# A change to a kernel

A Trainium2 kernel in raw Bass. Each change is traced through the code before it is run; then its result is given, and at the end why.

## The inputs

From the reference program:

~~~python
D_MODEL = 1024
BATCH = 1
SEQ = 512
DEPTH = 2
D_FF = 2816
N_MOD = 9
SSD_INNER = 1024
SSD_HEADDIM = 64
SSD_HEADS = SSD_INNER // SSD_HEADDIM
SSD_GROUPS = 2
SSD_STATE = 128
SSD_CONV = 5
SSD_CHUNK = 128
CONV_CH = SSD_INNER + 2 * SSD_GROUPS * SSD_STATE
MLA_HEADS = 8
QK_NOPE = 128
QK_ROPE = 64
V_DIM = 128
Q_LORA = 512
KV_LORA = 256
ATTN_WIDTH = MLA_HEADS * V_DIM
Q_BLOCK = 128
ROPE_THETA = 10000.0
IN_SPLITS = (SSD_INNER, CONV_CH, 2 * SSD_HEADS, Q_LORA, KV_LORA + QK_ROPE)
IN_COLS = sum(IN_SPLITS)
MIX_WIDTH = SSD_INNER + ATTN_WIDTH
EPS = 1e-6
kernel_name = 'hybrid_ssd_mla_macaron_encoder'
~~~

The reference program's inputs, by name, type and shape:

~~~text
x: float32 [1, 512, 1024]
c: float32 [1, 1024]
positions: int32 [1, 512]
ada_w: float32 [2, 1024, 9216]
ada_b: float32 [2, 9216]
norm_g: float32 [2, 3, 1024]
ffn_w_gate: float32 [2, 2, 1024, 2816]
ffn_w_up: float32 [2, 2, 1024, 2816]
ffn_w_down: float32 [2, 2, 2816, 1024]
w_in: float32 [2, 1024, 3424]
conv_w: float32 [2, 5, 1536]
conv_b: float32 [2, 1536]
dt_bias: float32 [2, 2, 16]
a_log: float32 [2, 2, 16]
d_skip: float32 [2, 16]
ssd_norm_g: float32 [2, 1024]
q_norm_g: float32 [2, 512]
w_q_b: float32 [2, 512, 1536]
kv_norm_g: float32 [2, 256]
w_kv_b: float32 [2, 256, 2048]
attn_norm_g: float32 [2, 1024]
w_out: float32 [2, 2048, 1024]
final_norm_g: float32 [1024]
~~~

## The kernel

This version passes the check below. Parts that the changes do not touch are left out, as marked.

~~~python
from contextlib import ExitStack
import numpy as np
import concourse.bass as bass
from concourse import mybir
F32 = mybir.dt.float32
F32R = mybir.dt.float32r
I32 = mybir.dt.int32
ACT = mybir.ActivationFunctionType
ALU = mybir.AluOpType
AXX = mybir.AxisListType.X
P = 128
DEPTH = 2
SEQ = 512
DM = 1024
DFF = 2816
KC = DM // P
FC = DFF // P
TC = SEQ // P
HEADS = 16
HD = 64
GRP = 2
NST = 128
KSZ = 5
CCH = (DM + 2 * GRP * NST) // P
MH = 8
NOPE, ROPE, VD = 128, 64, 128
QL, KVL = 512, 256
QC, KVC = QL // P, KVL // P
EPS = 1e-6
SOFT = 4 * TC
ATT_SCALE = float(NOPE + ROPE) ** -0.5
THETA = 10000.0
ITEM = 8 * P
UP_ITEMS = 2 * FC
DN_PER = 3
DN_ITEMS = KC * DN_PER
MX_ITEMS = 1 + CCH + 8 + QC + KVC + 1 + KC + 2 * 5 + KC
FF_ITEMS = UP_ITEMS + DN_ITEMS
NI = 2 * FF_ITEMS + MX_ITEMS
assert NI % 2 == 0 and FF_ITEMS % 2 == 0
TR = [0, 1] + list(range(4, CCH))
I_DT, I_CONV, I_Z = 0, 1, 1 + CCH
I_QA = I_Z + 8
I_KV = I_QA + QC
I_KR = I_KV + KVC
I_OS = I_KR + 1
I_MLA = I_OS + KC
I_OA = I_MLA + 10
P_CW = 0
P_CB = P_CW + CCH * KSZ
P_NG = P_CB + CCH
P_SG = P_NG + 3 * KC
P_QG = P_SG + KC
P_KG = P_QG + QC
P_AG = P_KG + KVC
P_AB = P_AG + KC
P_DB = P_AB + 72
P_AL = P_DB + 2 * HEADS
P_DS = P_AL + 2 * HEADS
NPAR = P_DS + HEADS
DVE_STEPS = 171
ADA_Q = 24
PRO_ANGLES = 12
TWO_PI = 2 * np.pi
# ... lines 65 to 67 left out
ROUND = 1.5 * 2.0 ** 23
PI_IN = 3.1415925
class Signal:
    def __init__(self, sem, per, first=0):
        self.sem, self.per, self.first = sem, per, first
    def at(self, layer, n):
        return layer * self.per + (self.first + n)
class Chain:
    def __init__(self, eng, sig, layer):
        self.eng, self.sig, self.layer, self.n = eng, sig, layer, 0
    def __call__(self, ins):
        ins.then_inc(self.sig.sem, 1)
        self.n += 1
        self.eng.wait_ge(self.sig.sem, self.sig.at(self.layer, self.n))
def build_trunk(nc, xT, cT, pos, invf, consts, params, finalg, w_up, w_dn, w_mx, w_ada, out):
# ... lines 83 to 85 left out
    def at(name, shape, dt, off):
        return nc.alloc_sbuf_tensor_at(name, shape, dt, offset=off)
    def sb(name, shape, dt=F32):
        size = 4
        for d in shape[1:]:
            size *= d
        off = top[0]
        top[0] += -(-size // 32) * 32
        return at(name, shape, dt, off)
    x = sb("x_res", [P, KC, SEQ])
    H0 = top[0]
    hH = sb("h_hi", [P, KC, SEQ], F32R)
    hL = sb("h_lo", [P, KC, SEQ], F32R)
# ... lines 99 to 105 left out
    par = sb("par", [P, NPAR])
# ... lines 107 to 114 left out
    stat = sb("norm_stat", [P, 2, 2, TC])
# ... lines 116 to 119 left out
    K = 1024
# ... lines 121 to 127 left out
    rawq = at("q_kv_raw", [P, 7, SEQ], F32, R0)
# ... lines 129 to 158 left out
    krH = at("kr_hi", [P, SEQ], F32R, R0 + 40 * K)
# ... lines 160 to 172 left out
    lsq = at("lora_sq", [P, 6, SEQ], F32, A0)
# ... lines 174 to 181 left out
    ps = ctx.enter_context(nc.psum_tensor("banks", [P, 8, SEQ], F32))
    cs_dram = nc.dram_tensor("cs_rows_dram", (2, HEADS, SEQ), F32, kind="Internal").ap()
    def sem(name, per=0, first=0):
        return Signal(ctx.enter_context(nc.semaphore(name)), per, first)
    go = sem("go")
    passed = {e: sem(f"passed_{e}") for e in ("gp", "dve", "pe")}
# ... lines 188 to 190 left out
    w_used = sem("w_used", NI, 2)
# ... lines 192 to 224 left out
    z_ev = sem("z_done", 2 * TC)
    q_ev = sem("q_raw_done", 7)
# ... lines 227 to 237 left out
    st_up = sem("state_done", 6)
# ... lines 239 to 247 left out
    off_rd = sem("y_off_read", TC)
# ... lines 249 to 256 left out
    y_f = sem("y_feat_done", 2 * TC)
    y_hi = sem("y_hi_done", 2 * TC)
    y_lo = sem("y_lo_done", 2 * TC)
    l_sq = sem("lora_sq_done", 6)
    l_sum = sem("lora_sum", 2)
    l_ms = sem("lora_ms", 2)
    l_rs = sem("lora_rstd", 2)
    l_row = sem("lora_row", 2)
# ... lines 265 to 303 left out
    def rows(ap):
        return ap.rearrange("a p n -> p (a n)")
    def per_head(tile, d, c):
        col = (d * TC + c) * HEADS
        return tile[:, col:col + HEADS].unsqueeze(2).to_broadcast([P, HEADS, HD])
    def heads(t):
        return t.rearrange("p (h n) -> p h n", n=HD)
    @block.sync
    def _(sp):
        sp.dma_start(cin[:, :], cT).then_inc(c_land.sem, 16)
        sp.dma_start(cst[:, :, :], consts).then_inc(pos_land.sem, 16)
        def ada_piece(group, k, m, wait):
            sp.wait_ge(ada_done.sem, wait)
            sp.wait_ge(go.sem, 1)
            src = w_ada[bass.ds(group * ADA_Q + (k * 3 + m), 1), :, :]
            sp.dma_start(ada_in[:, m, :], rows(src)).then_inc(ada_land[m].sem, 16)
# ... lines 320 to 331 left out
        with sp.Fori(0, DEPTH) as l:
            sp.wait_ge(x_new.sem, x_new.at(l, 0))
            sp.wait_ge(go.sem, 1)
            sp.dma_start(par[:, :], rows(params[bass.ds(l, 1), :, :])).then_inc(par_land.sem, 16)
            def item(n, src):
                sp.wait_ge(w_lo.sem, w_lo.at(l, n - 1))
                sp.wait_ge(go.sem, 1)
                slot = n % 2 if isinstance(n, int) else item.slot
                sp.dma_start(raw[slot][:, :], rows(src)).then_inc(w_land[slot].sem, 16)
            def ffn(j, first):
                up = l * (2 * UP_ITEMS) + j * UP_ITEMS
                dn = l * (2 * DN_ITEMS) + j * DN_ITEMS
                def up_items(i):
                    for q in range(4):
                        item.slot = q % 2
                        item(i * 4 + (first + q), w_up[bass.ds(up + i * 4 + q, 1), :, :])
# ... lines 348 to 374 left out
    def _(gp):
# ... lines 376 to 385 left out
        with gp.Fori(0, DEPTH) as l:
            def lo(n, slot):
                gp.wait_ge(w_hi.sem, w_hi.at(l, n + 1))
                gp.tensor_tensor(wL[slot][:, :], raw[slot][:, :], wH[slot][:, :],
                                 ALU.subtract).then_inc(w_lo.sem, 1)
            def zero(n_mod, n_x):
                gp.wait_ge(mod_sum.sem, mod_sum.at(l, n_mod))
                if n_x is not None:
                    gp.wait_ge(x_new.sem, x_new.at(l, n_x))
                gp.sem_inc(passed["gp"].sem, 1)
                gp.memset(acc[:, :, :], 0.0).then_inc(acc_zero.sem, 1)
# ... lines 397 to 409 left out
                    for q in range(2):
                        lo(i * 2 + (first + UP_ITEMS + 2 + q), q)
            ffn(0, 0)
            f = FF_ITEMS
            lo(f, 0)
            lo(f + 1, 1)
            with gp.Fori(1, (I_QA + 5) // 2) as i:
                for q in range(2):
                    lo(i * 2 + (f + q), q)
            def skip(c):
                gain = par[:, P_DS:P_DS + HEADS].unsqueeze(2).to_broadcast([P, HEADS, HD])
                gp.tensor_tensor(heads(xw[:, :]), heads(xtok[:, c, :]), gain,
                                 ALU.mult).then_inc(skip_x.sem, 1)
            def y_lo_part(c):
                for b in range(2):
                    gp.wait_ge(y_hi.sem, y_hi.at(l, 2 * c + b + 1))
                    put = (slice(None), slice(4 * b, 4 * b + 4), slice(c * P, (c + 1) * P))
                    gp.tensor_tensor(hL[put], yt[:, :, :], hH[put],
                                     ALU.subtract).then_inc(y_lo.sem, 1)
            gp.wait_ge(st_mm.sem, st_mm.at(l, 6))
            skip(0)
            lo(f + I_QA + 5, (I_QA + 5) % 2)
            lo(f + I_QA + 6, (I_QA + 6) % 2)
            for c in range(1, TC):
                gp.wait_ge(yd_mm.sem, yd_mm.at(l, 2 * c))
                skip(c)
                for d in range(2):
                    gp.tensor_tensor(heads(xdt[:, d, :]), heads(xtok[:, c, :]),
                                     per_head(dtt, d, c), ALU.mult).then_inc(x_dt.sem, 1)
                if c == 1:
                    lo(f + I_OS, I_OS % 2)
                    lo(f + I_OS + 1, (I_OS + 1) % 2)
                y_lo_part(c - 1)
            y_lo_part(TC - 1)
            gp.sem_inc(passed["gp"].sem, 1)
            with gp.Fori(I_OS // 2 + 1, I_MLA // 2 + 3) as i:
                for q in range(2):
                    lo(i * 2 + (f + q), q)
            def square_heads(hg):
                for h in range(4 * hg, 4 * hg + 4):
                    gp.wait_ge(o_ev.sem, o_ev.at(l, h + 1))
                    first = asum if h == 0 else asq
                    gp.tensor_tensor(first[:, :], ofm[:, h, :], ofm[:, h, :],
                                     ALU.mult).then_inc(a_sq.sem, 1)
                    gp.wait_ge(a_sq.sem, a_sq.at(l, h + 1))
                    if h:
                        gp.tensor_tensor(asum[:, :], asum[:, :], asq[:, :],
                                         ALU.add).then_inc(a_add.sem, 1)
                        gp.wait_ge(a_add.sem, a_add.at(l, h))
# ... lines 459 to 463 left out
            gp.sem_inc(passed["gp"].sem, 1)
# ... lines 465 to 469 left out
    def _(act):
# ... lines 471 to 476 left out
        with act.Fori(0, DEPTH) as l:
            def hi(n, slot, nth):
                act.wait_ge(w_land[slot].sem, w_land[slot].at(l, nth * 16))
                act.wait_ge(w_used.sem, w_used.at(l, n - 1))
                act.activation(wH[slot][:, :], raw[slot][:, :], ACT.Copy).then_inc(w_hi.sem, 1)
            def root(dst, src, inverse, n, done):
                act.wait_ge(inverse.sem, inverse.at(l, n))
                act.activation(dst, src, ACT.Sqrt).then_inc(done.sem, 1)
            def norm(n):
                root(stat[:, 0, 1, :], stat[:, 0, 0, :], ms_done, n + 1, rstd_done)
                for c in range(KC):
                    act.wait_ge(u_done.sem, u_done.at(l, n * KC + c + 1))
                    act.activation(hH[:, c, :], sq[:, c, :], ACT.Identity,
                                   bias=mod[:, n, 0, c:c + 1]).then_inc(h_hi.sem, 1)
            def ffn(j, first):
# ... lines 492 to 494 left out
                with act.Fori(0, FC // 2) as i:
                    for s in range(2):
                        n, nth = i * 4 + (first + 2 * s + 2), i * 2 + (first // 2 + s + 2)
                        hi(n, 0, nth)
                        act.wait_ge(w_used.sem, w_used.at(l, i * 4 + (first + 2 * s + 1)))
                        act.activation(sg[:, s, :], ps[:, s, :], ACT.Silu).then_inc(sg_done.sem, 1)
                        hi(i * 4 + (first + 2 * s + 3), 1, nth)
                        act.wait_ge(prod_done.sem, prod_done.at(l, i * 2 + (FC * j + s + 1)))
                        act.wait_ge(go.sem, 1)
                        act.activation(ffH[:, bass.ds(i * 2 + s, 1), :].rearrange("p a n -> p (a n)"),
                                       prod[s][:, :], ACT.Copy).then_inc(ff_hi.sem, 1)
                with act.Fori(0, DN_ITEMS // 2 - 1) as i:
                    for q in range(2):
                        hi(i * 2 + (first + UP_ITEMS + 2 + q), q, i + ((first + UP_ITEMS) // 2 + 2))
            ffn(0, 0)
            issued = [0]
            def ahead(n):
                while issued[0] <= n:
                    m = FF_ITEMS + issued[0]
                    hi(m, m % 2, m // 2 + 1)
                    issued[0] += 1
            def used(n):
                ahead(n + 1)
                act.wait_ge(w_used.sem, w_used.at(l, FF_ITEMS + n + 1))
            ahead(1)
            norm(1)
            used(I_DT)
            act.activation(dtf[:, :], ps[0:2 * HEADS, 4, :], ACT.Copy).then_inc(dt_cp.sem, 1)
            for s in range(CCH + 2):
                if s < CCH:
# ... lines 525 to 541 left out
                if s - 2 in TR:
# ... lines 543 to 546 left out
                    act.activation(dst, ps[:, 2 + c % 2, :].rearrange("p (t n) -> p t n", t=TC),
                                   ACT.Copy).then_inc(tev.sem, 1)
            ahead(I_Z + 1)
            act.wait_ge(cs_cp.sem, cs_cp.at(l, 1))
# ... lines 551 to 553 left out
            act.wait_ge(cs_out.sem, cs_out.at(l, 32))
            def load_rows(c, d):
                if c:
                    act.wait_ge(yd_mm.sem, yd_mm.at(l, 2 * c - 1 + d))
                src = cs_dram[d:d + 1, :, c * P:(c + 1) * P].to_broadcast([P, HEADS, P])
                act.dma_start(dec[:, d, :, :], src).then_inc(r_land[d].sem, 16)
            def decay_exp(c, d):
                act.wait_ge(d_dif.sem, d_dif.at(l, 2 * c + d + 1))
                act.activation(dec[:, d, :, :], dec[:, d, :, :], ACT.Exp).then_inc(d_ex.sem, 1)
            for d in range(2):
                load_rows(0, d)
            for z in range(2):
                used(I_Z + 4 * z + 1)
                used(I_Z + 4 * z + 3)
                for t in range(TC):
                    act.activation(zs[:, t, z * SEQ:(z + 1) * SEQ], ps[:, 4 + t, :],
                                   ACT.Silu).then_inc(z_ev.sem, 1)
            for d in range(2):
                decay_exp(0, d)
            for q in range(7):
                if q == 5:
                    ahead(I_QA + q + 1)
                    load_rows(1, 0)
                used(I_QA + q)
                act.activation(rawq[:, q, :], ps[:, 2 + q % 2, :], ACT.Copy).then_inc(q_ev.sem, 1)
            ahead(I_OS + 1)
            for c in range(TC):
                if c + 1 < TC:
                    decay_exp(c + 1, 0)
                    load_rows(c + 1, 1)
                if c == TC - 2:
                    for q in range(6):
                        act.activation(lsq[:, q, :], rawq[:, q, :], ACT.Square
                                       ).then_inc(l_sq.sem, 1)
                act.wait_ge(y_raw.sem, y_raw.at(l, c + 1))
                for g in range(GRP):
                    act.activation(yt2[:, g * SEQ:(g + 1) * SEQ], yb[:, g * SEQ:(g + 1) * SEQ],
                                   ACT.Square, accum_out=ssq[:, g:g + 1]).then_inc(y_sq.sem, 1)
                if c + 1 < TC:
                    decay_exp(c + 1, 1)
                root(ssq[:, 4:6], ssq[:, 2:4], y_ms, c + 1, y_rs)
                if c + 2 < TC:
                    load_rows(c + 2, 0)
                if c == TC - 1:
                    for q in range(2):
                        root(stat[:, q, 1, :], stat[:, q, 0, :], l_ms, q + 1, l_rs)
                for b in range(2):
                    act.wait_ge(y_f.sem, y_f.at(l, 2 * c + b + 1))
                    act.activation(hH[:, 4 * b:4 * b + 4, c * P:(c + 1) * P], yt[:, :, :],
                                   ACT.Copy).then_inc(y_hi.sem, 1)
            def rope(r, src, dst, item):
                if r:
                    act.wait_ge(rp_lo.sem, rp_lo.at(l, r))
                act.activation(rt[0][:, :], src, ACT.Copy).then_inc(rp_in.sem, 1)
                ahead(item)
                act.wait_ge(rp_out.sem, rp_out.at(l, r + 1))
                act.activation(dst, rt[0][:, :], ACT.Copy).then_inc(rp_hi.sem, 1)
            for c in range(6):
                if c % 2 == 0:
                    ahead(I_OS + 2 + c // 2)
                act.wait_ge(l_u.sem, l_u.at(l, c + 1))
                dst = qaH[:, c, :] if c < QC else ckH[:, c - QC, :]
                act.activation(dst, rawq[:, c, :], ACT.Copy).then_inc(l_hi.sem, 1)
            ahead(I_OS + 5)
            act.wait_ge(l_lo.sem, l_lo.at(l, 6))
            rope(0, rawq[:, 6, :], krH[:, :], I_OS + 6)
            for hg in range(2):
                i0 = I_MLA + 5 * hg
                used(i0)
                for h in range(4):
                    act.activation(kH[:, h, :], ps[:, h, :], ACT.Copy).then_inc(k_hi.sem, 1)
                used(i0 + 1)
                for t in range(TC):
                    act.activation(vH[:, t, :], ps[:, 4 + t, :], ACT.Copy).then_inc(v_hi.sem, 1)
                used(i0 + 2)
                for p in range(2):
                    rope(1 + 2 * hg + p, ps[:, p, :], qrH[:, p, :], i0 + 3)
                for p in range(2):
                    used(i0 + 3 + p)
                    for h in range(2):
                        act.activation(qnH[:, 2 * p + h, :], ps[:, 3 + 2 * p + h, :],
                                       ACT.Copy).then_inc(qn_hi.sem, 1)
                ahead(i0 + 6)
                for s in range(SOFT + 4):
                    n = SOFT * hg + s
                    if s > 3 and (s - 3) % TC == 0:
                        h = (n - 3) // TC - 1
                        act.wait_ge(o_mm.sem, o_mm.at(l, h + 1))
                        act.activation(ofm[:, h, :], ps[:, 2, :], ACT.Copy).then_inc(o_ev.sem, 1)
                    if 3 <= s < SOFT + 3:
                        m = n - 3
                        t = m % TC
                        act.wait_ge(p_tr.sem, p_tr.at(l, m + 1))
                        act.activation(ptH[:, :, t * P:(t + 1) * P],
                                       ps[:, 6 + m % 2, :].rearrange("p (k n) -> p k n", k=TC),
                                       ACT.Copy).then_inc(p_hi.sem, 1)
                    if s < SOFT:
                        act.wait_ge(s_mx.sem, s_mx.at(l, n + 1))
# ... lines 652 to 657 left out
            for c in range(MH):
                act.wait_ge(a_u.sem, a_u.at(l, c + 1))
                act.activation(hH[:, c, :], ofm[:, c, :], ACT.Copy).then_inc(a_hi.sem, 1)
            ahead(MX_ITEMS - 1)
            ffn(1, FF_ITEMS + MX_ITEMS)
        act.wait_ge(f_ms.sem, 1)
        act.activation(stat[:, 0, 1, :], stat[:, 0, 0, :], ACT.Sqrt).then_inc(f_rs.sem, 1)
    @block.vector
    def _(dve):
# ... lines 667 to 670 left out
        def pro(ins):
            ins.then_inc(p_step.sem, 1)
            steps[0] += 1
            dve.wait_ge(p_step.sem, steps[0])
        dve.wait_ge(csil_done.sem, 1)
        dve.wait_ge(acc_zero.sem, 1)
        def ada_piece(m, scalar, landed, own, piece=ada_in):
            for sig, n in (landed, own):
                dve.wait_ge(sig.sem, n)
            dve.scalar_tensor_tensor(acc[:, m, :], piece[:, m, :], scalar, acc[:, m, :],
                                     ALU.mult, ALU.add).then_inc(ada_done.sem, 1)
# ... lines 682 to 703 left out
        with dve.Fori(0, DEPTH) as l:
            do = Chain(dve, v_step, l)
            def modulation(g):
                dve.wait_ge(mod_sum.sem, mod_sum.at(l, g + 1))
                flat = mod[:, g, :, :].rearrange("p a c -> p (a c)")
                do(dve.tensor_tensor(flat, ps[:, 7, 0:ADA_Q],
                                     par[:, P_AB + g * ADA_Q:P_AB + (g + 1) * ADA_Q], ALU.add))
                do(dve.scalar_tensor_tensor(mod[:, g, 1, :], mod[:, g, 1, :], 1.0,
                                            par[:, P_NG + g * KC:P_NG + (g + 1) * KC],
                                            ALU.add, ALU.mult))
                if g != 1:
                    do(dve.tensor_scalar(mod[:, g, 2, :], mod[:, g, 2, :], 0.5, None, ALU.mult))
            def mean(which, bank, n, done):
                dst = stat[:, which, 0, :]
                do(dve.tensor_scalar(dst, ps[:, bank, 0:TC], 1.0 / n, EPS, ALU.mult, ALU.add))
                dve.reciprocal(dst, dst).then_inc(done.sem, 1)
# ... lines 720 to 723 left out
                def lo(c):
                    dve.wait_ge(h_hi.sem, h_hi.at(l, n * KC + c + 1))
                    dve.scalar_tensor_tensor(hL[:, c, :], sq[:, c, :], mod[:, n, 0, c:c + 1],
                                             hH[:, c, :], ALU.add, ALU.subtract
                                             ).then_inc(h_lo.sem, 1)
# ... lines 729 to 734 left out
            def residual(d, gate, bank):
                dst = x[:, bass.ds(d, 1), :].rearrange("p a n -> p (a n)")
                dve.scalar_tensor_tensor(dst, ps[:, bank, :], gate, dst,
                                         ALU.mult, ALU.add).then_inc(x_new.sem, 1)
            def square(d, n, new):
                src = x[:, bass.ds(d, 1), :].rearrange("p a n -> p (a n)")
                dve.wait_ge(x_new.sem, x_new.at(l, new))
                dve.wait_ge(sq_add.sem, sq_add.at(l, d + n * KC))
                dve.tensor_tensor(ms[:, :], src, src, ALU.mult).then_inc(sq_mul.sem, 1)
                dve.wait_ge(sq_mul.sem, sq_mul.at(l, d + (n * KC + 1)))
                dve.tensor_tensor(sqs[:, :], sqs[:, :], ms[:, :], ALU.add).then_inc(sq_add.sem, 1)
# ... lines 746 to 799 left out
            def halves(t):
                return t.rearrange("p (d t h) -> p d t h", d=2, t=TC)
            dtv, adv, xrv = halves(dtt), halves(adt), halves(sxr)
            def softplus_start():
                dve.wait_ge(dt_tr.sem, dt_tr.at(l, 1))
                for d in range(2):
                    src = ps[:, 5, 0:P].rearrange("p (t d h) -> p d t h", d=2, t=TC)[:, d, :, :]
                    bias = par[:, P_DB + d * HEADS:P_DB + (d + 1) * HEADS]
                    do(dve.tensor_tensor(xrv[:, d, :, :], src,
                                         bias.unsqueeze(1).to_broadcast([P, TC, HEADS]), ALU.add))
                dve.scalar_tensor_tensor(sab, sxr, -1.0, sxr, ALU.mult, ALU.max).then_inc(d_abs.sem, 1)
# ... lines 811 to 863 left out
            def weighted(d, c, n):
                if n:
                    dve.wait_ge(st_mm.sem, st_mm.at(l, n))
                dve.tensor_tensor(heads(xw[:, :]), heads(xtok[:, c, :]), per_head(uu, d, c),
                                  ALU.mult).then_inc(u_w.sem, 1)
            def bank2(b):
                return ps[:, b:b + 2, :].rearrange("p b n -> p (b n)")
            def add_state(dst, src, d, c, n):
                dve.wait_ge(st_mm.sem, st_mm.at(l, n + 1))
                if src is None:
                    dve.tensor_copy(dst, bank2(0)).then_inc(st_up.sem, 1)
                    return
                do(dve.tensor_tensor(heads(dst), heads(src), per_head(cdec, d, c), ALU.mult))
                dve.tensor_tensor(dst, dst, bank2(0), ALU.add).then_inc(st_up.sem, 1)
            for n, c in enumerate((3, 2, 1)):
                weighted(1, c, n)
                add_state(sbk[:, c - 1, :], sbk[:, c, :] if n else None, 1, c, n)
            def differences(c, d):
                dve.wait_ge(r_land[d].sem, r_land[d].at(l, 16 * (c + 1)))
                col = (d * TC + c) * HEADS
                at_s = sxr[:, col:col + HEADS].unsqueeze(2).to_broadcast([P, HEADS, P])
                do(dve.tensor_tensor(dec[:, d, :, :], dec[:, d, :, :], at_s, ALU.subtract))
                dve.tensor_scalar(dec[:, d, :, :], dec[:, d, :, :], 0.0, None,
                                  ALU.min).then_inc(d_dif.sem, 1)
            def masked(c, d):
                dve.wait_ge(d_ex.sem, d_ex.at(l, 2 * c + d + 1))
                view = dec[:, d, :, :].rearrange("p (g h) n -> p g h n", g=GRP)
                cb = cbm[:, d, c, :, :].unsqueeze(2).to_broadcast([P, GRP, HEADS // GRP, P])
                dve.tensor_tensor(view, view, cb, ALU.mult).then_inc(m_ok.sem, 1)
# ... lines 893 to 904 left out
            def off_parts(c):
# ... lines 906 to 914 left out
                if len(dirs) == 2:
                    ins = dve.tensor_tensor(yt2[:, :], yt2[:, :], yb[:, :], ALU.add)
                ins.then_inc(off_rd.sem, 1)
                dve.wait_ge(off_rd.sem, off_rd.at(l, c + 1))
            def y_features(c, b):
                dve.wait_ge(y_tr.sem, y_tr.at(l, 2 * c + b + 1))
                if 2 * c + b:
                    dve.wait_ge(y_lo.sem, y_lo.at(l, 2 * c + b))
                gain = par[:, P_SG + 4 * b:P_SG + 4 * b + 4].unsqueeze(2).to_broadcast([P, 4, P])
                dve.tensor_tensor(yt[:, :, :], ps[:, 6 + b, :].rearrange("p (k n) -> p k n", k=4),
                                  gain, ALU.mult).then_inc(y_f.sem, 1)
            differences(1, 0)
            for c in range(TC):
# ... lines 928 to 932 left out
                if c + 1 < TC:
                    masked(c + 1, 0)
                    differences(c + 1, 1)
                dve.wait_ge(y_sq.sem, y_sq.at(l, 2 * c + 2))
                do(dve.tensor_scalar(ssq[:, 2:4], ssq[:, 0:2], 1.0 / SEQ, EPS, ALU.mult, ALU.add))
                dve.reciprocal(ssq[:, 2:4], ssq[:, 2:4]).then_inc(y_ms.sem, 1)
                if c + 1 == TC:
                    dve.wait_ge(l_sum.sem, l_sum.at(l, 1))
                    mean(0, 4, QL, l_ms)
                    dve.wait_ge(l_sum.sem, l_sum.at(l, 2))
                    mean(1, 5, KVL, l_ms)
                dve.wait_ge(y_rs.sem, y_rs.at(l, c + 1))
                for g in range(GRP):
                    half = yb[:, g * SEQ:(g + 1) * SEQ]
                    dve.tensor_scalar(half, half, ssq[:, 4 + g:5 + g], None,
                                      ALU.mult).then_inc(y_nm.sem, 1)
                if c + 1 < TC:
                    masked(c + 1, 1)
                y_features(c, 0)
                if c + 2 < TC:
                    differences(c + 2, 0)
                y_features(c, 1)
            def mix_residual(first, d, bank):
                dve.wait_ge(w_used.sem, w_used.at(l, f + first + d + 1))
                dve.scalar_tensor_tensor(x[:, d, :], ps[:, bank + d % 2, :], mod[:, 1, 2, d:d + 1],
                                         x[:, d, :], ALU.mult, ALU.add).then_inc(x_new.sem, 1)
            def scaled(src, gain, row, n, sig_u, sig_hi, sig_lo, dsts, count):
                def lo(c):
                    dve.wait_ge(sig_hi.sem, sig_hi.at(l, c + 1))
                    h, lo_ = dsts(c)
                    dve.tensor_tensor(lo_, src[:, c, :], h, ALU.subtract).then_inc(sig_lo.sem, 1)
                for c in range(n, n + count):
                    dve.scalar_tensor_tensor(src[:, c, :], src[:, c, :], gain(c), row,
                                             ALU.mult, ALU.mult).then_inc(sig_u.sem, 1)
                    if c > n:
                        lo(c - 1)
                lo(n + count - 1)
            def rope(r, dstH, dstL):
                dve.wait_ge(rp_mm.sem, rp_mm.at(l, r + 1))
                if r:
                    dve.wait_ge(rp_lo.sem, rp_lo.at(l, r))
                do(dve.tensor_tensor(rt[1][:, :], ps[:, 2, :], sinT[:, :], ALU.mult))
                do(dve.tensor_tensor(rt[0][:, :], rt[0][:, :], cosT[:, :], ALU.mult))
                dve.tensor_tensor(rt[0][:, :], rt[0][:, :], rt[1][:, :],
                                  ALU.add).then_inc(rp_out.sem, 1)
                dve.wait_ge(rp_hi.sem, rp_hi.at(l, r + 1))
                dve.tensor_tensor(dstL, rt[0][:, :], dstH, ALU.subtract).then_inc(rp_lo.sem, 1)
            for d in range(KC):
                mix_residual(I_OS, d, 6)
                if d < 2:
                    dve.wait_ge(l_row.sem, l_row.at(l, 1))
                    scaled(rawq, lambda c: par[:, P_QG + c:P_QG + c + 1], ps[:, 4, :], 2 * d,
                           l_u, l_hi, l_lo, lambda c: (qaH[:, c, :], qaL[:, c, :]), 2)
                if d == 2:
                    dve.wait_ge(l_row.sem, l_row.at(l, 2))
                    scaled(rawq, lambda c: par[:, P_KG + c - QC:P_KG + c - QC + 1], ps[:, 5, :], QC,
                           l_u, l_hi, l_lo, lambda c: (ckH[:, c - QC, :], ckL[:, c - QC, :]), KVC)
                if d == 4:
                    rope(0, krH[:, :], krL[:, :])
            for hg in range(2):
                for h in range(4):
                    dve.wait_ge(k_hi.sem, k_hi.at(l, 4 * hg + h + 1))
                    dve.tensor_tensor(kL[:, h, :], ps[:, h, :], kH[:, h, :],
                                      ALU.subtract).then_inc(k_lo.sem, 1)
# ... lines 997 to 1045 left out
        dve.wait_ge(p_step.sem, PRO_ANGLES + 1)
        dve.reciprocal(stat[:, 0, 0, :], stat[:, 0, 0, :]).then_inc(f_ms.sem, 1)
        dve.wait_ge(f_row.sem, 1)
        for c in range(KC):
# ... lines 1050 to 1052 left out
    def _(pe):
        pe.sem_inc(w_used.sem, 2)
        pe.wait_ge(pos_land.sem, 64)
        def three(dst, aH, aL, bH, bL, first, last):
            pe.matmul(dst, aH, bH, start=first, stop=False)
            pe.matmul(dst, aH, bL, start=False, stop=False)
            return pe.matmul(dst, aL, bH, start=False, stop=last)
        def token_sums(bank, srcs):
            for t in range(TC):
                for k, src in enumerate(srcs):
                    last = pe.matmul(ps[:, bank, t:t + 1], src[:, t * P:(t + 1) * P], ones[:, 0:1],
                                     start=(k == 0), stop=(k == len(srcs) - 1))
            return last
        def token_row(bank, which):
            for t in range(TC):
                last = pe.matmul(ps[:, bank, t * P:(t + 1) * P],
                                 stat[:, which, 1, t:t + 1].to_broadcast([P, P]), ident,
                                 start=True, stop=True)
            return last
        with pe.Fori(0, DEPTH) as l:
            def mod_vectors(g):
                pe.wait_ge(ada_done.sem, ada_done.at(l, ADA_Q * g))
                for q in range(3 * KC):
                    m, c = divmod(q, KC)
                    last = pe.matmul(ps[:, 7, q:q + 1], acc[:, m, c * P:(c + 1) * P],
                                     ones[:, 0:1], start=True, stop=True)
                last.then_inc(mod_sum.sem, 1)
            def sum_squares(n):
                pe.wait_ge(sq_add.sem, sq_add.at(l, n * KC))
                token_sums(6, [sqs[:, :]]).then_inc(n_sum.sem, 1)
                pe.wait_ge(rstd_done.sem, rstd_done.at(l, n + 1))
                token_row(6, 0).then_inc(n_row.sem, 1)
            def blocks(dst, slot, n, rhsH, rhsL, k0=0, last=KC, width=P, off=0,
                       arrive=None):
                for b in range(n):
                    if arrive is not None:
                        pe.wait_ge(arrive[0].sem, arrive[0].at(l, arrive[1] + b + 1))
                    w = slice(b * width + off, b * width + off + P)
                    k = k0 + b
                    end = three(dst, wH[slot][:, w], wL[slot][:, w], rhsH[:, k, :], rhsL[:, k, :],
                                k == 0, k == last - 1)
                return end
# ... lines 1095 to 1122 left out
            def ready(n):
                pe.wait_ge(w_lo.sem, w_lo.at(l, f + n + 1))
                return n % 2
# ... lines 1126 to 1128 left out
            for k in range(KC):
                pe.wait_ge(h_lo.sem, h_lo.at(l, KC + k + 1))
                w = slice(k * 2 * HEADS, (k + 1) * 2 * HEADS)
                last = three(ps[0:2 * HEADS, 4, :], wH[slot][:, w], wL[slot][:, w],
                             hH[:, k, :], hL[:, k, :], k == 0, k == KC - 1)
            last.then_inc(w_used.sem, 1)
            for s in range(CCH + 2):
                if s < CCH:
                    if s >= 2:
                        pe.wait_ge(conv.sem, conv.at(l, s - 1))
                    slot = ready(I_CONV + s)
                    blocks(ps[:, s % 2, :], slot, KC, hH, hL).then_inc(w_used.sem, 1)
                if s == 0:
                    pe.wait_ge(dt_cp.sem, dt_cp.at(l, 1))
# ... lines 1143 to 1178 left out
            last.then_inc(cb_mm.sem, 1)
            def state(c, n):
                pe.wait_ge(u_w.sem, u_w.at(l, n + 1))
                for g in range(GRP):
                    last = pe.matmul(ps[:, g, :], btok[:, c, g * NST:(g + 1) * NST],
                                     xw[:, g * SEQ:(g + 1) * SEQ], start=True, stop=True)
                last.then_inc(st_mm.sem, 1)
            pe.wait_ge(cs_cp.sem, cs_cp.at(l, 1))
            for z in range(2):
                if z:
                    pe.wait_ge(z_ev.sem, z_ev.at(l, TC))
                for q in range(4):
                    slot = ready(I_Z + 4 * z + q)
                    for t in range(TC):
                        tok = slice(t * P, (t + 1) * P)
                        for b in range(2):
                            k = 2 * q + b
                            w = slice(b * SEQ, (b + 1) * SEQ)
                            last = three(ps[:, 4 + t, :], hH[:, k, tok], hL[:, k, tok],
                                         wH[slot][:, w], wL[slot][:, w], k == 0, k == KC - 1)
                    last.then_inc(w_used.sem, 1)
                    n = 4 * z + q - 2
                    if n in (0, 2, 4):
                        if n:
                            pe.wait_ge(st_up.sem, st_up.at(l, n // 2))
                        state(3 - n // 2, n // 2)
            def off_diagonal(c):
                tok = slice(c * P, (c + 1) * P)
                if c:
                    pe.wait_ge(off_rd.sem, off_rd.at(l, c))
                for d in range(2):
                    if c == (TC - 1 if d else 0):
                        continue
                    src = sbk[:, c, :] if d else sf[c - 1][:, :]
                    for g in range(GRP):
                        last = pe.matmul(ps[:, 2 + 2 * d + g, :], cfm[:, g, tok],
                                         src[:, g * SEQ:(g + 1) * SEQ], start=True, stop=True)
                last.then_inc(off_mm.sem, 1)
                if c:
                    pe.wait_ge(part_rd.sem, part_rd.at(l, c))
                pe.wait_ge(skip_x.sem, skip_x.at(l, c + 1))
                for g in range(GRP):
                    pe.matmul(ps[:, g, :], ident, xw[:, g * SEQ:(g + 1) * SEQ],
                              start=True, stop=False)
            def diagonal(c, d):
                pe.wait_ge(x_dt.sem, x_dt.at(l, 2 * c + d + 1))
                pe.wait_ge(m_ok.sem, m_ok.at(l, 2 * c + d + 1))
                for h in range(HEADS):
                    g, col = divmod(h * HD, SEQ)
                    last = pe.matmul(ps[:, g, col:col + HD], dec[:, d, h, :],
                                     xdt[:, d, h * HD:(h + 1) * HD],
                                     start=False, stop=(h % 8 == 7 and d == 1))
                last.then_inc(yd_mm.sem, 1)
            def transposed(c):
                pe.wait_ge(y_nm.sem, y_nm.at(l, 2 * c + 2))
                if c:
                    pe.wait_ge(y_f.sem, y_f.at(l, 2 * c))
                for b in range(2):
                    for k in range(4):
                        col = (4 * b + k) * P
                        last = pe.transpose(ps[:, 6 + b, k * P:(k + 1) * P], yb[:, col:col + P],
                                            ident)
                    last.then_inc(y_tr.sem, 1)
            pe.wait_ge(cb_ok.sem, cb_ok.at(l, 1))
            for q in range(7):
                if q >= 2:
                    pe.wait_ge(q_ev.sem, q_ev.at(l, q - 1))
                slot = ready(I_QA + q)
                blocks(ps[:, 2 + q % 2, :], slot, KC, hH, hL).then_inc(w_used.sem, 1)
                if q < 3:
                    pe.wait_ge(st_up.sem, st_up.at(l, 3 + q))
                    state(q, 3 + q)
                if q == 4:
                    pe.wait_ge(st_up.sem, st_up.at(l, 6))
                    pe.wait_ge(z_ev.sem, z_ev.at(l, 2 * TC))
                    off_diagonal(0)
                    diagonal(0, 0)
                    diagonal(0, 1)
            pe.wait_ge(q_ev.sem, q_ev.at(l, 7))
            for c in range(TC):
                if c + 1 < TC:
                    off_diagonal(c + 1)
                    diagonal(c + 1, 0)
                    transposed(c)
                    diagonal(c + 1, 1)
                else:
                    pe.wait_ge(l_sq.sem, l_sq.at(l, 6))
                    token_sums(4, [lsq[:, q, :] for q in range(QC)]).then_inc(l_sum.sem, 1)
                    token_sums(5, [lsq[:, QC + q, :] for q in range(KVC)]).then_inc(l_sum.sem, 1)
                    transposed(c)
                    for q in range(2):
                        pe.wait_ge(l_rs.sem, l_rs.at(l, q + 1))
                        token_row(4 + q, q).then_inc(l_row.sem, 1)
            def rotate(r):
                pe.wait_ge(rp_in.sem, rp_in.at(l, r + 1))
                pe.matmul(ps[:, 2, :], perm, rt[0][:, :], start=True, stop=True
                          ).then_inc(rp_mm.sem, 1)
            def out_half(first, new, bank, arrive=None):
                for d in range(KC):
                    pe.wait_ge(x_new.sem, x_new.at(l, new + d - 1))
                    slot = ready(first + d)
                    blocks(ps[:, bank + d % 2, :], slot, KC, hH, hL,
                           arrive=None if d else arrive).then_inc(w_used.sem, 1)
                    if first == I_OS and d == 4:
                        rotate(0)
            pe.wait_ge(y_lo.sem, y_lo.at(l, 2 * TC))
            out_half(I_OS, KC, 6)
            pe.wait_ge(l_lo.sem, l_lo.at(l, 6))
            pe.wait_ge(rp_lo.sem, rp_lo.at(l, 1))
            for hg in range(2):
# ... lines 1289 to 1293 left out
                for h in range(4):
                    for k in range(KVC):
                        w = slice((k * 4 + h) * P, (k * 4 + h + 1) * P)
                        last = three(ps[:, h, :], wH[slot][:, w], wL[slot][:, w],
                                     ckH[:, k, :], ckL[:, k, :], k == 0, k == KVC - 1)
                last.then_inc(w_used.sem, 1)
                slot = ready(i0 + 1)
                if hg == 0:
                    pe.wait_ge(x_new.sem, x_new.at(l, 2 * KC))
                for t in range(TC):
                    tok = slice(t * P, (t + 1) * P)
                    for k in range(KVC):
                        w = slice(k * SEQ, (k + 1) * SEQ)
                        last = three(ps[:, 4 + t, :], ckH[:, k, tok], ckL[:, k, tok],
                                     wH[slot][:, w], wL[slot][:, w], k == 0, k == KVC - 1)
                last.then_inc(w_used.sem, 1)
                pe.wait_ge(k_lo.sem, k_lo.at(l, 4 * hg + 4))
                slot = ready(i0 + 2)
                for p in range(2):
                    last = blocks(ps[:, p, :], slot, QC, qaH, qaL, last=QC, width=2 * P, off=p * P)
                last.then_inc(w_used.sem, 1)
                for p in range(2):
                    rotate(1 + 2 * hg + p)
                    pe.wait_ge(rp_out.sem, rp_out.at(l, 2 + 2 * hg + p))
                pe.wait_ge(v_lo.sem, v_lo.at(l, 4 * hg + 4))
                for p in range(2):
                    slot = ready(i0 + 3 + p)
                    for h in range(2):
                        last = blocks(ps[:, 3 + 2 * p + h, :], slot, QC, qaH, qaL, last=QC,
                                      width=2 * P, off=h * P)
                    last.then_inc(w_used.sem, 1)
                pe.wait_ge(rp_lo.sem, rp_lo.at(l, 3 + 2 * hg))
                pe.wait_ge(qn_lo.sem, qn_lo.at(l, 4 * hg + 4))
# ... lines 1327 to 1358 left out
            pe.wait_ge(a_add.sem, a_add.at(l, MH - 1))
            token_sums(6, [asum[:, :]]).then_inc(a_sum.sem, 1)
            pe.wait_ge(a_rs.sem, a_rs.at(l, 1))
            token_row(6, 0).then_inc(a_row.sem, 1)
            out_half(I_OA, 2 * KC, 4, (a_lo, 0))
            ffn(1, FF_ITEMS + MX_ITEMS)
# ... lines 1365 to 1368 left out
def chunks(v, n):
    return np.swapaxes(v.reshape(v.shape[:-1] + (n, P)), -1, -2)
def blocks_of(w, cols):
    w = w[:, cols]
    return np.transpose(w.reshape(-1, P, w.shape[1]), (1, 0, 2)).reshape(P, -1)
def padded(a):
    out = np.zeros((P, ITEM), a.dtype)
    out[:, :a.shape[1]] = a
    return out
def up_items(g, u):
    out = []
    for f in range(FC):
        for w in (g, u):
            out.append(blocks_of(w, slice(f * P, (f + 1) * P)))
    return out
def down_items(w):
    out = []
    for d in range(KC):
        b = blocks_of(w, slice(d * P, (d + 1) * P))
        out += [padded(b[:, q * ITEM:(q + 1) * ITEM]) for q in range(DN_PER)]
    return out
# ... lines 1390 to 1421 left out
def kernel(**inputs):
# ... lines 1423 to 1429 left out
        first = m % ROPE < ROPE // 2
# ... lines 1431 to 1435 left out
    def wide(v):
        return np.broadcast_to(v.reshape(1, -1), (P, v.size))
# ... lines 1438 to 1466 left out
    args = [nc.dram_tensor(n, v.shape, mybir.dt.from_np(v.dtype), kind="ExternalInput").ap()
            for n, v in arrays.items()]
    out = nc.dram_tensor("out", (P, KC, SEQ), F32, kind="ExternalOutput").ap()
# ... lines 1470 to 1474 left out
~~~

## The check

Each version is built for the chip and then run in the instruction-level simulator with its race detector on. The run must end, and the outputs must be finite and agree with the reference within bounds. A version can fail by a data race, a semaphore race, a deadlock, NaN or inf, wrong values, a read of memory that it has not written, or a refusal by the build. The simulator fills memory that was never written with NaN and refuses most reads of bytes that still belong to an earlier tile.

## Change 1, to the kernel above

~~~diff
--- before.py
+++ after.py
@@ -413,7 +413,7 @@
             f = FF_ITEMS
             lo(f, 0)
             lo(f + 1, 1)
-            with gp.Fori(1, (I_QA + 5) // 2) as i:
+            with gp.Fori(1, (I_QA + 3) // 2) as i:
                 for q in range(2):
                     lo(i * 2 + (f + q), q)
             def skip(c):
@@ -428,8 +428,8 @@
                                      ALU.subtract).then_inc(y_lo.sem, 1)
             gp.wait_ge(st_mm.sem, st_mm.at(l, 6))
             skip(0)
-            lo(f + I_QA + 5, (I_QA + 5) % 2)
-            lo(f + I_QA + 6, (I_QA + 6) % 2)
+            for q in range(3, 5):
+                lo(f + I_QA + q, (I_QA + q) % 2)
             for c in range(1, TC):
                 gp.wait_ge(yd_mm.sem, yd_mm.at(l, 2 * c))
                 skip(c)
@@ -437,8 +437,8 @@
                     gp.tensor_tensor(heads(xdt[:, d, :]), heads(xtok[:, c, :]),
                                      per_head(dtt, d, c), ALU.mult).then_inc(x_dt.sem, 1)
                 if c == 1:
-                    lo(f + I_OS, I_OS % 2)
-                    lo(f + I_OS + 1, (I_OS + 1) % 2)
+                    for n in range(I_QA + 5, I_OS + 2):
+                        lo(f + n, n % 2)
                 y_lo_part(c - 1)
             y_lo_part(TC - 1)
             gp.sem_inc(passed["gp"].sem, 1)
@@ -570,13 +570,12 @@
                                    ACT.Silu).then_inc(z_ev.sem, 1)
             for d in range(2):
                 decay_exp(0, d)
-            for q in range(7):
-                if q == 5:
-                    ahead(I_QA + q + 1)
-                    load_rows(1, 0)
+            def raw_out(q):
                 used(I_QA + q)
                 act.activation(rawq[:, q, :], ps[:, 2 + q % 2, :], ACT.Copy).then_inc(q_ev.sem, 1)
-            ahead(I_OS + 1)
+            for q in range(3):
+                raw_out(q)
+            load_rows(1, 0)
             for c in range(TC):
                 if c + 1 < TC:
                     decay_exp(c + 1, 0)
@@ -589,9 +588,17 @@
                 for g in range(GRP):
                     act.activation(yt2[:, g * SEQ:(g + 1) * SEQ], yb[:, g * SEQ:(g + 1) * SEQ],
                                    ACT.Square, accum_out=ssq[:, g:g + 1]).then_inc(y_sq.sem, 1)
+                if c == 0:
+                    raw_out(3)
                 if c + 1 < TC:
                     decay_exp(c + 1, 1)
+                if c == 0:
+                    raw_out(4)
                 root(ssq[:, 4:6], ssq[:, 2:4], y_ms, c + 1, y_rs)
+                if c == 0:
+                    raw_out(5)
+                    raw_out(6)
+                    ahead(I_OS + 1)
                 if c + 2 < TC:
                     load_rows(c + 2, 0)
                 if c == TC - 1:
@@ -1248,7 +1255,7 @@
                 if q < 3:
                     pe.wait_ge(st_up.sem, st_up.at(l, 3 + q))
                     state(q, 3 + q)
-                if q == 4:
+                if q == 2:
                     pe.wait_ge(st_up.sem, st_up.at(l, 6))
                     pe.wait_ge(z_ev.sem, z_ev.at(l, 2 * TC))
                     off_diagonal(0)
~~~

### Trace

1. The diff, hunk by hunk.
- gp loop: `Fori(1, (I_QA + 5) // 2)` becomes `(I_QA + 3) // 2`. Touches raw, wH, wL, `w_hi`, `w_lo`.
- gp after `skip(0)`: two `lo` calls become `q` 3 and 4.
- gp at `c == 1`: two `lo` calls become `range(I_QA + 5, I_OS + 2)`.
- act: the loop of seven copies becomes `raw_out(q)` for 0 to 2, then `load_rows(1, 0)`. Touches rawq, banks 2 and 3, `q_ev`, `r_land[0]`.
- act at `c == 0`: `raw_out` 3 to 6 are spread through the trip, then `ahead(I_OS + 1)`.
- pe: `off_diagonal(0)`, `diagonal(0, 0)` and `diagonal(0, 1)` move from `q == 4` to `q == 2`. Touches banks 0, 1, 4, 5.

2. Constants: CCH = 12, I_Z = 13, I_QA = 21, I_KV = 25, I_KR = 27, I_OS = 28, I_MLA = 36. The q/kv items are 21 to 27.

3. Does gp still produce each low part once, in order? `Fori(1, 12)` gives items 2..23. Then `q` 3, 4 give 24, 25. At `c == 1`, `range(26, 30)` gives 26..29. The later `Fori(15, 21)` starts at 30. FF_ITEMS is even, so `n % 2` matches the slot `q` of the loops (24 in slot 0, 25 in slot 1). The sequence has neither gap nor repeat, and `w_hi.at(l, n + 1)` counts stay correct.

4. Does act still produce each high part in order? `used(n)` calls `ahead(n + 1)`, and `issued` is a Python counter, so order is forced. `raw_out(0)`..`raw_out(2)` issue 22, 23, 24. `raw_out(3)`..`raw_out(6)` issue 25, 26, 27, 28. `ahead(29)` issues 29, whose `hi` waits `w_used.at(l, n - 1)`; with first = 2 this means item 27 has been used, which `raw_out(6)` has just awaited. Nothing is requested before its predecessor in the slot is consumed.

5. Can pe reach the early diagonals? At q = 2 it needs `ready(23)`: gp lo(23) is in the loop's last trip and hi(23) comes in `raw_out(1)`. `state(2, 5)` brings `st_mm` to 6. gp, past its loop, meets `st_mm.at(l, 6)` and runs `skip(0)`. gp does not need item 24 before this. pe then waits `st_up` 6, `z_ev` 8 and `skip_x` 1. All z copies precede `raw_out(0)` on act; the DVE lines holding the forward states and chunk 0 masks are left out (893 to 904), but `decay_exp(0, d)` still precedes the q copies. These waits can be met.

6. Does `state` share banks with the diagonals? Both use banks 0 and 1. All six states are issued by q = 2, and `pe.wait_ge(st_up.sem, st_up.at(l, 6))` stands before `off_diagonal(0)`, so DVE has read the last state. The identity matmuls open banks 0, 1 with `start=True`, and the diagonals accumulate. The Trainium skill's PSUM page says a start clears its own bank only; q = 3..6 write banks 3, 2, 3, 2, so they clear no bits of banks 0 and 1.

7. Is act's first trip a cycle? Order: decay_exp(1,0), load_rows(1,1), `y_raw` 1, squares, raw_out(3), decay_exp(1,1), raw_out(4), root, raw_out(5), raw_out(6), ahead(29), load_rows(2,0).
- load_rows(1,0) needs `yd_mm` 1, decay_exp(1,0) needs `d_dif` 3 from `differences(1, 0)`, and load_rows(1,1) needs `yd_mm` 2. pe's chunk 0 diagonals supply both counts before q = 3.
- `y_raw` comes from left-out lines 928 to 932; the chunk 0 PSUM results are issued already.
- raw_out(3): pe q = 3 needs `q_ev` 2 and w_lo of 24. hi(24) was issued in raw_out(2), and gp does lo(24) directly after `skip(0)`.
- decay_exp(1,1) needs `d_dif` 4: DVE does `masked(1, 0)` with `d_ex` 3 and `differences(1, 1)` with `r_land[1]` at 32, both already supplied by act.

8. raw_out(4): pe q = 4 needs `q_ev` 3 and item 25. hi(25) is issued in raw_out(3); gp then runs lo(25). hi(26) is issued before act waits for item 25 use; its predecessor 24 is used. root needs `y_ms` 1, which needs only `y_sq` 2. raw_out(5): pe q = 5 needs lo(26), which gp reaches after `yd_mm` 2, `skip(1)` and two xdt products. Could those block? `yd_mm` 2 stands before q = 3 on pe, so no. raw_out(6) follows with lo(27), hi(27) coming from raw_out(5). Then lo(28), lo(29) have hi(28), hi(29). The chain runs forward.

9. Does gp at `y_lo_part(0)` block a needed item? It waits `y_hi`, behind act's `y_f`, DVE `y_features`, and pe `transposed(0)`. pe leaves the q loop with `q_ev` 7, runs `off_diagonal(1)` (`skip_x` 2, issued before lo(26)), `diagonal(1, 0)` (`x_dt` 3, `m_ok` 3), then `transposed(0)`, whose `y_nm` follows root. load_rows(2,0) needs `yd_mm` 3, from `diagonal(1, 0)`. No item after 29 is needed before chunk 3 ends. The cycle suspected here does not exist.

10. PSUM overlap between raw copies and off-diagonal terms: `off_diagonal(0)` skips d = 0 (`c == (TC - 1 if d else 0)`), so it writes banks 4, 5. Banks 2, 3 are first taken by `off_diagonal(1)`, after `pe.wait_ge(q_ev.sem, q_ev.at(l, 7))`. Inside the q loop, pe's write at q waits `q_ev` q - 1, thus the copy of q - 2 from the same bank. Bank 3 under act and bank 2 under pe are different banks. DVE reading y from banks 0, 1 and 4, 5 meets neither.

11. SBUF lifetimes. Item 24 still reads hH, hL while DVE and act write yb, yt2. Could those share bytes with hH, hL? The declarations are left out, but previously items 26 and 27 read all of hH, hL beside the same unordered writes, which would show the same overlap. The intended rewrite of hH is `y_hi`, after raw_out(6) on act, which awaits item 27 use; hL follows `y_hi`. rawq slices 3 to 6 land later but still before the `lsq` squares at `c == TC - 2`: act waits `yd_mm` 3 in load_rows(2,0) before them, and pe raises it behind `q_ev` 7; token sums wait on `l_sq`. DVE's later reads of rawq pass through signals act sends much later. Slice 6 is read by `rope` on act.

12. dec reuse: load_rows(1,0) waits `yd_mm` 1, so pe has finished reading `dec[:, 0]`; load_rows(1,1) waits `yd_mm` 2. `skip(1)` overwrites xw after `yd_mm` 2, past the identity matmuls reading it. xdt is rewritten after the same wait.

13. Sync-side loads: `item` waits w_lo of an earlier item in number order; the mixer sequence is left out but its numbering is unchanged. `hi` takes `m // 2 + 1` landings per slot, which matches sequential issue. No semaphore gains a second incrementing engine, and the count of each per layer is unchanged.

14. Weighing: no fault was found. The riskiest new access is pe's bank 2/3 projection for q = 3..6 after chunk 0 output started, with copies interleaved in act's chunk 0 trip; `q_ev.at(l, q - 1)` and the final `q_ev.at(l, 7)` close it. The remaining risk is a wait in the left-out DVE lines. The forecast is that the version passes.

Verdict before the run: it passes the check (chance of passing: 90 in 100).

### Result

The version passed the check.

## Why change 1 passed

A near version failed with a data race:

~~~text
RaceCondition: Single-core race (core 0)
READ(h_hi_50) without proper synchronization with prior op WRITE(h_hi_50) which is Activation instruction #225, but this READ is only synchronized with Activation instructions through #224.
Prior Instruction I-1862 : ACT Activation wait:S[y_feat_done]>=R[Activation_tmp_1800] out=[dt.float32r@h_hi_50_set+2048:[[4096, 128], [512, 4], [1, 128]]] in=[dt.float32@y_feat_91_set:[[512, 128], [1, 512]], 0, 1, 0] func=ActivationFunctionType.Copy  update:S[y_hi_done]++1
[cut]
~~~

From that version to this one (the hunks that bear on the fault; 11 others are left out):

~~~diff
--- before.py
+++ after.py
@@ -588,11 +589,20 @@
                     act.activation(yt2[:, g * SEQ:(g + 1) * SEQ], yb[:, g * SEQ:(g + 1) * SEQ],
                                    ACT.Square, accum_out=ssq[:, g:g + 1]).then_inc(y_sq.sem, 1)
-                if c + 1 < TC:
-                    raw_out(3 + c, 5)
+                if c == 0:
+                    raw_out(3)
                 if c + 1 < TC:
                     decay_exp(c + 1, 1)
+                if c == 0:
+                    raw_out(4)
                 root(ssq[:, 4:6], ssq[:, 2:4], y_ms, c + 1, y_rs)
+                if c == 0:
+                    raw_out(5)
+                    raw_out(6)
+                    ahead(I_OS + 1)
                 if c + 2 < TC:
                     load_rows(c + 2, 0)
+                if c == TC - 1:
+                    for q in range(2):
+                        root(stat[:, q, 1, :], stat[:, q, 0, :], l_ms, q + 1, l_rs)
                 for b in range(2):
                     act.wait_ge(y_f.sem, y_f.at(l, 2 * c + b + 1))
@@ -1242,23 +1248,20 @@
                     last.then_inc(y_tr.sem, 1)
             pe.wait_ge(cb_ok.sem, cb_ok.at(l, 1))
-            for q in range(3):
+            for q in range(7):
                 if q >= 2:
                     pe.wait_ge(q_ev.sem, q_ev.at(l, q - 1))
                 slot = ready(I_QA + q)
                 blocks(ps[:, 2 + q % 2, :], slot, KC, hH, hL).then_inc(w_used.sem, 1)
-                pe.wait_ge(st_up.sem, st_up.at(l, 3 + q))
-                state(q, 3 + q)
-            pe.wait_ge(st_up.sem, st_up.at(l, 6))
-            pe.wait_ge(z_ev.sem, z_ev.at(l, 2 * TC))
-            off_diagonal(0)
-            for d in range(2):
-                diagonal(0, d)
-            pe.wait_ge(q_ev.sem, q_ev.at(l, 3))
+                if q < 3:
+                    pe.wait_ge(st_up.sem, st_up.at(l, 3 + q))
+                    state(q, 3 + q)
+                if q == 2:
+                    pe.wait_ge(st_up.sem, st_up.at(l, 6))
+                    pe.wait_ge(z_ev.sem, z_ev.at(l, 2 * TC))
+                    off_diagonal(0)
+                    diagonal(0, 0)
+                    diagonal(0, 1)
+            pe.wait_ge(q_ev.sem, q_ev.at(l, 7))
             for c in range(TC):
-                pe.wait_ge(off_rd.sem, off_rd.at(l, c + 1))
-                if c:
-                    pe.wait_ge(q_ev.sem, q_ev.at(l, 3 + c))
-                slot = ready(I_QA + 3 + c)
-                blocks(ps[:, 5, :], slot, KC, hH, hL).then_inc(w_used.sem, 1)
                 if c + 1 < TC:
                     off_diagonal(c + 1)
~~~

The easiest break was the reuse of `hH` and `hL`. The q and kv projections of items 21 to 27 read every token column of them, and each chunk's y features then overwrite them. In the passing version act calls `raw_out(5)` and `raw_out(6)` under `if c == 0`, before the chunk 0 copies into `hH`. `raw_out(6)` runs `used(27)`, a wait on `w_used`, so all seven projections have finished. On pe, `pe.wait_ge(q_ev.sem, q_ev.at(l, 7))` also stands before `transposed(0)`, which `y_f` depends on. gp writes `hL` only after `y_hi`.

The near version issued `raw_out(3 + c, 5)` one per chunk but the last, and pe did `slot = ready(I_QA + 3 + c)` and `blocks(ps[:, 5, :], ...)` inside the chunk loop. Act had then awaited only item 24 before chunk 0's copies. The message's write starts at element 2048 = 4 * 512 with 4 chunks of 128 columns, which is `hH[:, 4:8, 0:128]`, chunk 0 with b = 1. The reader is not named. Likely it is pe's block for item 25, in trip `c` = 1 of its chunk loop; gp's lines in the near version, which raise `w_lo`, are not printed. It should read the normalized input, and those columns already receive y. The rule, from the message and the code, is that the last old read must be ordered before the first overwrite.

On a chip. No chip run of this version is shown, and a pass in the simulator leaves that open.

The trace in hindsight. The forecast was right. Step 11 decided it: the rewrite of `hH` is "after raw_out(6) on act, which awaits item 27 use". Steps 4 and 7 to 9 support it by showing that the awaited items can arrive.

Step 11 is false in "beside the same unordered writes". Before the change act's Square into `yt2` followed all seven copies, so `used(I_QA + 6)` had ordered it after item 27; only the DVE writes could run beside items 26 and 27. The pass settles the `yt2` overlap doubt for the simulator; the declarations are not printed.

Step 14 ranks pe's bank 2/3 projection as the riskiest access; the near run points to `hH`. Steps 5, 7 and 11 rested partly on left-out lines.

To carry over. When projections are moved among chunk steps that overwrite their input buffer, list the last item that reads the whole buffer and check that a wait on its completion stands before the first chunk's overwrite.
